# A change to a kernel

A Trainium2 kernel in Tile for eight cores. Each change is traced through the code before it is run; then its result is given, and at the end why.

## The inputs

From the reference program:

~~~python
D_MODEL = 2048
BATCH = 1
SEQ = 512
DEPTH = 1
D_MIX = D_MODEL
D_ATTN = D_MIX // 2
D_GMLP = D_MIX - D_ATTN
HEAD_DIM = 128
N_HEADS = D_ATTN // HEAD_DIM
N_KV_HEADS = 2
GQA_GROUP = N_HEADS // N_KV_HEADS
WINDOW = 128
ATTN_BLOCK = 128
GMLP_GROUP_DIM = 128
N_GMLP_GROUPS = D_GMLP // GMLP_GROUP_DIM
GMLP_CHUNK = 128
D_FF = 5632
CONV_WIDTH = 3
EPS = 1e-6
Q_COLS = N_HEADS * HEAD_DIM
KV_COLS = N_KV_HEADS * HEAD_DIM
IN_COLS = Q_COLS + 2 * KV_COLS + 2 * D_GMLP
kernel_name = "hymba_style_window_gqa_chunked_gmlp_convffn_encoder"
_first_inputs = setup_float32
_narrow_inputs = setup_float32
~~~

The reference program's inputs, by name, type and shape, before any split over the cores:

~~~text
x: bfloat16 [1, 512, 2048]
norm1_g: bfloat16 [1, 2048]
w_in: bfloat16 [1, 2048, 3584]
gmlp_v_norm_g: bfloat16 [1, 1024]
gmlp_ws: bfloat16 [1, 8, 128, 128]
gmlp_b: bfloat16 [1, 8, 128]
attn_sink: bfloat16 [1, 8]
attn_out_norm_g: bfloat16 [1, 1024]
gmlp_out_norm_g: bfloat16 [1, 1024]
w_out: bfloat16 [1, 2048, 2048]
norm2_g: bfloat16 [1, 2048]
w_up: bfloat16 [1, 2048, 11264]
conv_w: bfloat16 [1, 3, 11264]
conv_b: bfloat16 [1, 11264]
w_down: bfloat16 [1, 5632, 2048]
final_g: bfloat16 [2048]
~~~

## The kernel

This version passes the check below.

~~~python
import concourse.bass as bass
from concourse import mybir
from concourse.masks import make_identity
F32 = mybir.dt.float32
BF = mybir.dt.bfloat16
I32 = mybir.dt.int32
AF = mybir.ActivationFunctionType
OP = mybir.AluOpType
AX = mybir.AxisListType
ENG = mybir.EngineType
ALL = ("core_a", "core_b", "hbm")
Q4 = ("core_a", "core_b")
S = 512
D = 2048
KC = 16
EPS = 1e-6
FF = 704
NB = 4
C0 = 0.7978845608028654
C1 = 0.044715
def input_shard_spec():
    return {
        "w_out": (None, None, ALL),
        "w_down": (None, None, ALL),
        "gmlp_ws": (None, Q4, None, None),
        "gmlp_b": (None, Q4, None),
        "attn_sink": (None, Q4),
        "gmlp_v_norm_g": (None, Q4),
        "attn_out_norm_g": (None, Q4),
        "gmlp_out_norm_g": (None, Q4),
        "norm2_g": (None, ALL),
        "final_g": (ALL,),
    }
def bmid(ap, n):
    return ap.unsqueeze(1).to_broadcast([ap.shape[0], n, ap.shape[1]])
def blast(ap, n):
    return ap.unsqueeze(2).to_broadcast([ap.shape[0], ap.shape[1], n])
def kernel(tc, ins, outs):
    nc = tc.nc
    out = outs[0]
    pid = nc.partition_id()
    hf = pid % 2
    quad = pid // 2
    groups = [list(range(8))]
    V, A, P, T = nc.vector, nc.scalar, nc.gpsimd, nc.tensor
    MANUAL = {ENG.PE, ENG.Activation, ENG.DVE, ENG.Pool, ENG.SP}
    def make_gather(c):
        sems = list(c.sems)
        def gather(dst, src):
            s = sems.pop(0)
            inc = c.remote_dma_broadcast_einops(dst, src, remote_sem=s, repeat="R p f -> S p R f")
            c.wait_inc(s, inc, acquire=[dst])
        return gather
    def bl(n):
        return slice(n * 128, (n + 1) * 128)
    early_cm = tc.sbuf_pool(name="early", bufs=1)
    with (
        tc.sbuf_pool(name="keep", bufs=1) as keep,
        tc.sbuf_pool(name="work", bufs=2) as work,
        tc.psum_pool(name="psb", bufs=4) as psb,
        tc.psum_pool(name="pss", bufs=4) as pss,
        tc.manual_schedule(engines=MANUAL),
    ):
        def big(dt=F32):
            return psb.tile([128, 512], dt, name="big", tag="big")
        def sm(dt=F32):
            return pss.tile([128, 512], dt, name="sm", tag="sm")
        early = early_cm.__enter__()
        xr_ = early.tile([128, 2, KC, 128], BF, name="xr", tag="t0")
        xr = [xr_[:, 0], xr_[:, 1]]
        xT = early.tile([128, 2, KC, 128], BF, name="xT")
        sq = early.tile([128, 2, KC, 128], BF, name="sq", tag="t1")
        wkv = early.tile([128, KC, 128], BF, name="wkv")
        wq = early.tile([128, KC, 256], BF, name="wq")
        wvg = early.tile([128, KC, 256], BF, name="wvg")
        xrow = early.tile([128, NB, 256], BF, name="xrow")
        wA = [keep.tile([128, KC, 256], BF, name=f"wA{h}") for h in range(2)]
        wB = [keep.tile([128, KC, 448], BF, name=f"wB{h}") for h in range(2)]
        identf = keep.tile([128, 128], F32, name="identf")
        ident = keep.tile([128, 128], BF, name="ident")
        onesf = keep.tile([128, 128], F32, name="onesf")
        ones = keep.tile([128, 128], BF, name="ones")
        prm1 = early.tile([16, 128], BF, name="prm1")
        prm2 = early.tile([8, 128], BF, name="prm2")
        pcol = keep.tile([128, 24], F32, name="pcol")
        g1 = pcol[:, 0:16]
        g2 = pcol[:, 16:18]
        ga = pcol[:, 18:20]
        gg = pcol[:, 20:22]
        gv = pcol[:, 22:24]
        b_row = early.tile([1, 2, 128], BF, name="b_row")
        sink_r = early.tile([1, 2], BF, name="sink_r")
        ws = early.tile([128, 2, 128], BF, name="ws")
        gf_r = early.tile([1, 256], BF, name="gf_r")
        cw = early.tile([4, 2, FF], BF, name="cw")
        cwm = early.tile([4, 128], BF, name="cwm")
        gf = keep.tile([128, 256], F32, name="gf")
        cpar = keep.tile([128, 11, 4], F32, name="cpar")
        r2 = keep.tile([128, S], F32, name="r2")
        x2 = keep.tile([128, NB, 256], F32, name="x2")
        x2m = [keep.tile([128, 258], BF, name=f"x2m{n}") for n in range(NB)]
        x2e = [keep.tile([128, 8, 258], BF, name=f"x2e{n}") for n in range(NB)]
        kvm = early.tile([128, 256], BF, name="kvm")
        kve = early.tile([128, 8, 256], BF, name="kve")
        mam = [early.tile([128, 258], BF, name=f"mam{n}") for n in range(2)]
        mgm = [early.tile([128, 258], BF, name=f"mgm{n}") for n in range(2)]
        mae = [early.tile([128, 8, 258], BF, name=f"mae{n}") for n in range(2)]
        mge = [early.tile([128, 8, 258], BF, name=f"mge{n}") for n in range(2)]
        slopes = early.tile([128, 8], F32, name="slopes")
        slope = early.tile([128, 2], F32, name="slope")
        padc = early.tile([128, 3], F32, name="padc")
        pad = early.tile([128, 2], F32, name="pad")
        rel = early.tile([128, 384], F32, name="rel")
        mask = early.tile([128, 384], F32, name="mask")
        absr = early.tile([128, 384], F32, name="absr")
        bias = early.tile([128, 2, 2, 384], F32, name="bias")
        r1 = early.tile([128, 256], F32, name="r1")
        r1c = early.tile([128, 2], F32, name="r1c")
        r1g = early.tile([128, 2], F32, name="r1g")
        kpad = early.tile([128, 6 * 128], BF, name="kpad")
        vpad = early.tile([128, 6 * 128], BF, name="vpad")
        vv = early.tile([128, NB, 128], BF, name="vv")
        qT = early.tile([128, 2, 2, 128], BF, name="qT")
        wsT = early.tile([128, 2, 128], BF, name="wsT")
        b_bc = early.tile([128, 2, 128], F32, name="b_bc")
        sinkc = early.tile([128, 2], F32, name="sinkc")
        vg = early.tile([128, 4, 128], BF, name="vg")
        rv = early.tile([128, 4], F32, name="rv")
        w_in = ins["w_in"][0].rearrange("(k p) c -> p k c", p=128)
        w_up = ins["w_up"][0].rearrange("(k p) c -> p k c", p=128)
        w_dn = ins["w_down"][0]
        mhalf = keep.tile([128, 4], F32, name="mhalf")
        def rsqrt(dst, src, scale, eps):
            w = src.shape[1]
            ms = work.tile([128, 4], F32, name="ms")[:, 0:w]
            V.tensor_scalar(out=ms, in0=src, scalar1=scale, scalar2=eps, op0=OP.mult, op1=OP.add)
            P.tensor_tensor(out=dst, in0=ms, in1=mhalf[:, 0:w], op=OP.pow)
        V.memset(ones[:], 1.0)
        for b in range(2):
            nc.sync.dma_start_transpose(out=xr[b], in_=ins["x"][0, bass.ds(hf * 256 + b * 128, 128), :])
        A.dma_start(out=prm1[:], in_=ins["norm1_g"][0].rearrange("(k p) -> k p", p=128))
        A.activation(out=pad[:], in_=ones[:, 0:2], func=AF.Exp)
        for kk in range(0, KC, 8):
            nc.sync.dma_start(out=wq[:, kk:kk + 8, :], in_=w_in[:, kk:kk + 8, bass.ds(quad * 256, 256)])
        make_identity(nc, identf[:])
        P.iota(rel[:], pattern=[[1, 384]], base=-128, channel_multiplier=-1, allow_small_or_imprecise_dtypes=True)
        V.memset(onesf[:], 1.0)
        for h in range(8):
            V.memset(slopes[:, h:h + 1], -(2.0 ** -(h + 1)))
        V.memset(padc[:], 0.0)
        V.memset(padc[:, 1:2], -1e30)
        P.memset(kpad[:], 0.0)
        P.memset(vpad[:], 0.0)
        V.tensor_copy(ident[:], identf[:])
        V.tensor_copy(slope[:], slopes[:, bass.ds(quad * 2, 2)])
        V.tensor_copy(pad[:], padc[:, bass.ds(1 - hf, 2)])
        P.dma_start(out=prm2[0:2, :], in_=ins["norm2_g"][0].rearrange("(k p) -> k p", p=128))
        P.dma_start(out=prm2[2:4, :], in_=ins["attn_out_norm_g"][0].rearrange("(k p) -> k p", p=128))
        P.dma_start(out=prm2[4:6, :], in_=ins["gmlp_out_norm_g"][0].rearrange("(k p) -> k p", p=128))
        P.dma_start(out=prm2[6:8, :], in_=ins["gmlp_v_norm_g"][0].rearrange("(k p) -> k p", p=128))
        P.dma_start(out=b_row[:], in_=ins["gmlp_b"][:])
        P.dma_start(out=sink_r[:], in_=ins["attn_sink"][:, :])
        P.dma_start(out=ws[:], in_=ins["gmlp_ws"][0].rearrange("h p f -> p h f"))
        P.dma_start(out=gf_r[:], in_=ins["final_g"][:].unsqueeze(0))
        V.memset(mhalf[:], -0.5)
        pt = sm(BF)
        T.transpose(pt[:, 0:16], prm1[:], ident[0:16, 0:16])
        V.tensor_copy(pcol[:, 0:16], pt[:, 0:16])
        V.scalar_tensor_tensor(out=absr[:], in0=rel[:], scalar=-1.0, in1=rel[:], op0=OP.mult, op1=OP.max)
        V.tensor_scalar(out=mask[:], in0=absr[:], scalar1=128.5, scalar2=-1e30, op0=OP.is_gt, op1=OP.mult)
        def hold(dst, src):
            V.tensor_copy(dst[0:1], src[0:1])
        for kk in (0, 8):
            hold(wkv[:, kk, 0:1], mask[:, 0:1])
            A.dma_start(out=wkv[:, kk:kk + 8, :], in_=w_in[:, kk:kk + 8, bass.ds(1024 + quad * 128, 128)])
        def bias_of(h):
            for lb in range(2):
                V.scalar_tensor_tensor(out=bias[:, h, lb, :], in0=absr[:], scalar=slope[:, h:h + 1], in1=mask[:], op0=OP.mult, op1=OP.add)
        bias_of(0)
        with tc.collective(
            replica_groups=groups, shared_outs=[kve[:]] + [t[:] for t in mae + mge + x2e], sems=1 + 4 + NB
        ) as cc_:
            gather = make_gather(cc_)
            H = KC // 2
            for b, lo, hi in ((0, 0, 8), (0, 8, 16), (1, 0, 6), (1, 6, 12)):
                V.tensor_tensor(out=xT[:, b, lo:hi, :], in0=xr[b][:, lo:hi, :], in1=blast(g1[:, lo:hi], 128), op=OP.mult)
            P.tensor_tensor(out=xT[:, 1, 12:16, :], in0=xr[1][:, 12:16, :], in1=blast(g1[:, 12:16], 128), op=OP.mult)
            stc = sm()
            pkv = big()
            warm = big()
            def stat1(b, hh):
                A.activation(out=sq[:, b, hh * H:hh * H + H], in_=xr[b][:, hh * H:hh * H + H, :], func=AF.Square)
                for k in range(hh * H, hh * H + H):
                    T.matmul(stc[:, b:b + 1], sq[:, b, k, :], ones[:, 0:1], start=(k == 0), stop=(k == KC - 1))
            def kv(lo, hi):
                for k in range(lo, hi):
                    T.matmul(pkv[:, 0:256], wkv[:, k, :], xT[:, :, k, :], start=(k == 0), stop=(k == KC - 1))
            def warm_up(n):
                for i in range(n):
                    T.matmul(warm[:, 0:128], ones[:], ones[:], start=True, stop=True)
            warm_up(36)
            stat1(0, 0)
            warm_up(10)
            stat1(0, 1)
            warm_up(9)
            kv(0, 6)
            stat1(1, 0)
            kv(6, 12)
            stat1(1, 1)
            kv(12, 16)
            rsqrt(r1c[:], stc[:, 0:2], 1.0 / D, EPS)
            bias_of(1)
            for lb in range(2):
                ap = bias[:, :, lb, lb * 256:lb * 256 + 128]
                V.tensor_scalar(out=ap, in0=ap, scalar1=pad[:, lb:lb + 1], scalar2=None, op0=OP.add)
            pr1 = sm()
            for b in range(2):
                T.matmul(pr1[:, bl(b)], r1c[:, b:b + 1].to_broadcast([128, 128]), identf[:], start=True, stop=True)
            A.activation(out=r1[:], in_=pr1[:, 0:256], func=AF.Copy)
            V.tensor_tensor(out=kvm[:], in0=pkv[:, 0:256], in1=r1[:], op=OP.mult)
            gather(kve[:], kvm[:])
            wu = early.tile([128, KC, 256], BF, name="wu", tag="t1")
            wo = early.tile([128, KC, 256], BF, name="wo", tag="t0")
            hold(wvg[:, 0, 0:1], kvm[:, 0:1])
            hold(wvg[:, 8, 0:1], kvm[:, 0:1])
            for t, off in ((wvg, 2560), (wu, 1536)):
                for kk in range(0, KC, 8):
                    nc.sync.dma_start(out=t[:, kk:kk + 8, :], in_=w_in[:, kk:kk + 8, bass.ds(off + quad * 256, 256)])
            nc.sync.dma_start(
                out=xrow[:], in_=ins["x"][0].rearrange("(n p) d -> p n d", p=128)[:, :, bass.ds(pid * 256, 256)]
            )
            for h in range(2):
                nc.sync.dma_start(out=cw[0:3, h, :], in_=ins["conv_w"][0, :, bass.ds(h * 5632 + pid * FF, FF)])
                nc.sync.dma_start(out=cw[3:4, h, :], in_=ins["conv_b"][:, bass.ds(h * 5632 + pid * FF, FF)])
            w_o = ins["w_out"][0].rearrange("(k p) c -> p k c", p=128)
            for kk in range(0, KC, 8):
                nc.sync.dma_start(out=wo[:, kk:kk + 8, :], in_=w_o[:, kk:kk + 8, :])
            pq = {}
            def q_proj(b):
                pq[b] = big()
                for h in range(2):
                    for k in range(KC):
                        T.matmul(pq[b][:, bl(h)], wq[:, k, bl(h)], xT[:, b, k, :], start=(k == 0), stop=(k == KC - 1))
            def q_evac(b):
                V.scalar_tensor_tensor(
                    out=qT[:, b], in0=pq[b][:, 0:256].rearrange("p (h f) -> p h f", h=2),
                    scalar=128.0 ** -0.5, in1=bmid(r1[:, bl(b)], 2), op0=OP.mult, op1=OP.mult,
                )
            q_proj(0)
            pt = sm(BF)
            T.transpose(pt[:, 0:8], prm2[:], ident[0:8, 0:8])
            for h in range(2):
                T.transpose(pt[:, 128 + h * 128:256 + h * 128], ws[:, h, :], ident[:])
            V.tensor_copy(pcol[:, 16:24], pt[:, 0:8])
            V.tensor_copy(wsT[:].rearrange("p h f -> p (h f)"), pt[:, 128:384])
            pt = sm()
            T.matmul(pt[:, 0:256], ones[0:1, :], b_row[:].rearrange("p h f -> p (h f)"), start=True, stop=True)
            T.matmul(pt[:, 256:258], ones[0:1, :], sink_r[:], start=True, stop=True)
            V.tensor_copy(b_bc[:].rearrange("p h f -> p (h f)"), pt[:, 0:256])
            V.tensor_copy(sinkc[:], pt[:, 256:258])
            V.tensor_scalar(out=r1g[:], in0=r1c[:], scalar1=C1 ** 0.5, scalar2=None, op0=OP.mult)
            q_proj(1)
            q_evac(0)
            V.tensor_copy(kpad[:, 128:640].rearrange("p (a f) -> p a f", a=2), kve[:, bass.ds((pid // 4) * 2, 2), :])
            q_evac(1)
            V.tensor_copy(vpad[:, 128:640].rearrange("p (a f) -> p a f", a=2), kve[:, bass.ds((pid // 4) * 2 + 4, 2), :])
            units = [(0, 0), (0, 1), (1, 0), (1, 1)]
            scs = []
            for lb, h in units:
                ps = sm()
                T.matmul(ps[:, 0:384], qT[:, lb, h, :], kpad[:, bass.ds(hf * 256 + lb * 128, 384)], start=True, stop=True)
                scs.append(ps)
            exs, dens = {}, {}
            def soft_a(u):
                lb, h = units[u]
                sc = work.tile([128, 384], F32, name="sc")
                mx = work.tile([128, 1], F32, name="mx", bufs=4)
                V.tensor_tensor_reduce(
                    out=sc[:], in0=scs[u][:, 0:384], in1=bias[:, h, lb, :], scale=1.0, scalar=sinkc[:, h:h + 1],
                    op0=OP.add, op1=OP.max, accum_out=mx[:],
                )
                nm = work.tile([128, 1], F32, name="nm", bufs=4)
                V.tensor_scalar(out=nm[:], in0=mx[:], scalar1=-1.0, scalar2=None, op0=OP.mult)
                ex = early.tile([128, 384], BF, name="ex", bufs=4)
                den = work.tile([128, 2], F32, name="den", bufs=4)
                A.activation(out=ex[:], in_=sc[:], func=AF.Exp, bias=nm[:], accum_out=den[:, 0:1])
                A.activation(out=den[:, 1:2], in_=sinkc[:, h:h + 1], func=AF.Exp, bias=nm[:])
                exs[u], dens[u] = ex, den
            def soft_b(us):
                rds = {}
                for u in us:
                    rds[u] = work.tile([128, 1], F32, name="rd", bufs=4)
                    V.tensor_tensor(out=rds[u][:], in0=dens[u][:, 0:1], in1=dens[u][:, 1:2], op=OP.add)
                for u in us:
                    V.reciprocal(out=rds[u][:], in_=rds[u][:])
                for u in us:
                    V.tensor_scalar(out=exs[u][:], in0=exs[u][:], scalar1=rds[u][:], scalar2=None, op0=OP.mult)
            for t in mam + mgm + x2m:
                V.memset(t[:, 257:258], 0.0)
            pvg, pu, zvs, zus, gws = {}, {}, {}, {}, {}
            def vproj(b):
                pvg[b] = big()
                for k in range(KC):
                    T.matmul(pvg[b][:, 0:256], xT[:, b, k, :], wvg[:, k, :], start=(k == 0), stop=(k == KC - 1))
            def uproj(b, h):
                if h == 0:
                    pu[b] = big()
                for k in range(KC):
                    T.matmul(pu[b][:, bl(h)], wu[:, k, bl(h)], xT[:, b, k, :], start=(k == 0), stop=(k == KC - 1))
            def gelu_1(z):
                w = early.tile([128, 256], F32, name="gw", bufs=4)
                A.activation(out=w[:], in_=z[:], func=AF.Square, scale=C1 ** 0.5)
                gws[id(z)] = w
            def gelu_2(z):
                w = gws[id(z)]
                V.scalar_tensor_tensor(out=w[:], in0=w[:], scalar=1.0, in1=z[:], op0=OP.add, op1=OP.mult)
                A.activation(out=w[:], in_=w[:], func=AF.Tanh, scale=C0)
            def gelu_3(z):
                w = gws[id(z)]
                V.scalar_tensor_tensor(out=z[:], in0=w[:], scalar=1.0, in1=z[:], op0=OP.add, op1=OP.mult)
            def zv_of(b):
                zvs[b] = early.tile([128, 256], F32, name="zv", bufs=2)
                w = early.tile([128, 256], F32, name="gw", bufs=4)
                V.tensor_scalar(out=zvs[b][:], in0=pvg[b][:, 0:256], scalar1=r1c[:, b:b + 1], scalar2=None, op0=OP.mult)
                A.activation(out=w[:], in_=pvg[b][:, 0:256], func=AF.Square, scale=r1g[:, b:b + 1])
                gws[id(zvs[b])] = w
            def zu_of(b):
                zus[b] = early.tile([128, 256], F32, name="zu", bufs=2)
                V.tensor_tensor(
                    out=zus[b][:].rearrange("p (h f) -> p h f", h=2), in0=pu[b][:, 0:256].rearrange("p (h f) -> p h f", h=2),
                    in1=bmid(r1[:, bl(b)], 2), op=OP.mult,
                )
                gelu_1(zus[b])
            vsss = {}
            def v_sq(b):
                vsss[b] = work.tile([128, 2], F32, name="vss")
                for h in range(2):
                    vsq = early.tile([128, 128], F32, name="vsq", bufs=2)
                    A.activation(out=vsq[:], in_=zvs[b][:, bl(h)], func=AF.Square, accum_out=vsss[b][:, h:h + 1])
            def v_stat(b):
                rsqrt(rv[:, b * 2:b * 2 + 2], vsss[b][:], 0.25 / 128, EPS)
            def v_out(b):
                V.scalar_tensor_tensor(
                    out=vg[:, b * 2:b * 2 + 2, :], in0=zvs[b][:].rearrange("p (a f) -> p a f", a=2), scalar=0.5,
                    in1=blast(rv[:, b * 2:b * 2 + 2], 128), op0=OP.mult, op1=OP.mult,
                )
            pts, osqs = {}, {}
            def p_transpose(u):
                pt = sm(BF)
                for i in range(3):
                    T.transpose(pt[:, bl(i)], exs[u][:, bl(i)], ident[:])
                pT = work.tile([128, 384], BF, name="pT")
                A.activation(out=pT[:], in_=pt[:, 0:384], func=AF.Copy)
                pts[u] = pT
            def p_v(u):
                lb, h = units[u]
                po = sm()
                for i in range(3):
                    T.matmul(po[:, 0:128], vv[:, lb + i, :], pts[u][:, bl(i)], start=(i == 0), stop=(i == 2))
                osq = work.tile([128, 128], BF, name="osq", bufs=4)
                A.activation(out=osq[:], in_=po[:, 0:128], func=AF.Square)
                V.tensor_scalar(out=mam[lb][:, bl(h)], in0=po[:, 0:128], scalar1=ga[:, h:h + 1], scalar2=None, op0=OP.mult)
                osqs[u] = osq
            def o_send(lb):
                pst = sm()
                for h in range(2):
                    T.matmul(pst[:, 0:1], osqs[lb * 2 + h][:], ones[:, 0:1], start=(h == 0), stop=(h == 1))
                V.tensor_copy(mam[lb][:, 256:257], pst[:, 0:1])
                gather(mae[lb][:], mam[lb][:])
            gts, gsqs = {}, {}
            def gate(lb):
                pg = sm()
                for h in range(2):
                    T.matmul(pg[:, bl(h)], vg[:, lb * 2 + h, :], wsT[:, h, :], start=True, stop=True)
                gt = early.tile([128, 2, 128], F32, name="gt", bufs=2)
                for h in range(2):
                    V.scalar_tensor_tensor(out=gt[:, h, :], in0=pg[:, bl(h)], scalar=gv[:, h:h + 1], in1=b_bc[:, h, :], op0=OP.mult, op1=OP.add)
                gts[lb] = gt
            def gmul(lb):
                gm = early.tile([128, 2, 128], F32, name="gm", bufs=2)
                V.scalar_tensor_tensor(
                    out=gm[:], in0=gts[lb][:], scalar=0.5, in1=zus[lb][:].rearrange("p (h f) -> p h f", h=2),
                    op0=OP.mult, op1=OP.mult,
                )
                gsq = early.tile([128, 2, 128], BF, name="gsq", bufs=2)
                A.activation(out=gsq[:], in_=gm[:], func=AF.Square)
                for h in range(2):
                    V.tensor_scalar(out=mgm[lb][:, bl(h)], in0=gm[:, h, :], scalar1=gg[:, h:h + 1], scalar2=None, op0=OP.mult)
                gsqs[lb] = gsq
            def g_send(lb):
                pst = sm()
                for h in range(2):
                    T.matmul(pst[:, 0:1], gsqs[lb][:, h, :], ones[:, 0:1], start=(h == 0), stop=(h == 1))
                V.tensor_copy(mgm[lb][:, 256:257], pst[:, 0:1])
                gather(mge[lb][:], mgm[lb][:])
            def load_wA(h, kk, src):
                hold(wA[h][:, kk, 0:1], src)
                nc.sync.dma_start(out=wA[h][:, kk:kk + 8, :], in_=w_up[:, kk:kk + 8, bass.ds(h * 5632 + pid * FF, 256)])
            soft_a(0)
            soft_a(1)
            soft_a(2)
            soft_b([0])
            soft_a(3)
            soft_b([1])
            vproj(0)
            pt = sm(BF)
            for i in range(4):
                T.transpose(pt[:, bl(i)], vpad[:, bass.ds(hf * 256 + i * 128, 128)], ident[:])
            V.tensor_copy(vv[:].rearrange("p n f -> p (n f)"), pt[:])
            zv_of(0)
            vproj(1)
            p_transpose(0)
            p_transpose(1)
            soft_b([2, 3])
            zv_of(1)
            gelu_2(zvs[0])
            uproj(0, 0)
            gelu_2(zvs[1])
            gelu_3(zvs[0])
            v_sq(0)
            p_v(0)
            p_v(1)
            p_transpose(2)
            p_transpose(3)
            gelu_3(zvs[1])
            v_sq(1)
            v_stat(0)
            uproj(0, 1)
            o_send(0)
            load_wA(0, 0, mam[0][:, 256:257])
            p_v(2)
            p_v(3)
            v_out(0)
            v_stat(1)
            zu_of(0)
            uproj(1, 0)
            gate(0)
            v_out(1)
            gelu_2(zus[0])
            o_send(1)
            load_wA(0, 8, mam[1][:, 256:257])
            uproj(1, 1)
            gelu_3(zus[0])
            gate(1)
            gmul(0)
            zu_of(1)
            order = [0, 2, 1, 3]
            pcs = {}
            def c_half(n, part, src):
                lb, hh = n % 2, n // 2
                if part == 0:
                    pcs[n] = big()
                i = 0
                for j in range(4):
                    for h in range(2):
                        T.matmul(
                            pcs[n][:, part * 256:(part + 1) * 256], src[lb][:, 2 * j + hh, bl(h)],
                            wo[:, part * 8 + 2 * j + h, :], start=(i == 0), stop=(i == 7),
                        )
                        i += 1
            def mix_stat(lb, src, nm):
                tot = work.tile([128, 2], F32, name="tot" + nm)
                V.tensor_reduce(
                    out=tot[:], in_=src[lb][:, :, 256].rearrange("p (j h) -> p h j", h=2), axis=AX.X, op=OP.add
                )
                rr = work.tile([128, 2], F32, name="rr" + nm)
                rsqrt(rr[:], tot[:], 1.0 / 1024, EPS)
                return rr
            ras, rgs, xas = {}, {}, {}
            def x2_attn(n):
                xa = early.tile([128, 256], F32, name="xa", bufs=4)
                V.scalar_tensor_tensor(
                    out=xa[:], in0=pcs[n][:, 0:256], scalar=ras[n % 2][:, n // 2:n // 2 + 1], in1=xrow[:, n, :],
                    op0=OP.mult, op1=OP.add,
                )
                xas[n] = xa
            def x2_send(n):
                V.scalar_tensor_tensor(
                    out=x2[:, n, :], in0=pcs[n][:, 256:512], scalar=rgs[n % 2][:, n // 2:n // 2 + 1], in1=xas[n][:],
                    op0=OP.mult, op1=OP.add,
                )
                jk = work.tile([128, 256], F32, name="jk")
                ss = work.tile([128, 1], F32, name="ss")
                A.activation(out=jk[:], in_=x2[:, n, :], func=AF.Square, accum_out=ss[:])
                pt = sm()
                for j in range(2):
                    T.transpose(pt[:, bl(j)], x2[:, n, bl(j)], identf[:])
                V.tensor_scalar(out=x2m[n][:, bl(0)], in0=pt[:, bl(0)], scalar1=g2[:, 0:1], scalar2=None, op0=OP.mult)
                A.activation(out=x2m[n][:, bl(1)], in_=pt[:, bl(1)], func=AF.Copy, scale=g2[:, 1:2])
                V.tensor_copy(x2m[n][:, 256:257], ss[:])
                gather(x2e[n][:], x2m[n][:])
            c_half(0, 0, mae)
            c_half(2, 0, mae)
            g_send(0)
            load_wA(1, 0, mgm[0][:, 256:257])
            gelu_2(zus[1])
            ras[0] = mix_stat(0, mae, "a")
            gelu_3(zus[1])
            gmul(1)
            c_half(1, 0, mae)
            c_half(3, 0, mae)
            g_send(1)
            x2_attn(0)
            x2_attn(2)
            pt = sm()
            T.matmul(pt[:, 0:256], ones[0:1, :], gf_r[:], start=True, stop=True)
            A.activation(out=gf[:], in_=pt[:, 0:256], func=AF.Copy)
            A.activation(out=cwm[:].rearrange("p (h f) -> p h f", h=2), in_=cw[:, :, 640:704], func=AF.Copy)
            ras[1] = mix_stat(1, mae, "a")
            rgs[0] = mix_stat(0, mge, "g")
            x2_attn(1)
            x2_attn(3)
            pt = sm(BF)
            for m in range(11):
                src = cw[:, m // 5, (m % 5) * 128:(m % 5 + 1) * 128] if m < 10 else cwm[:]
                T.transpose(pt[:, m * 4:m * 4 + 4], src, ident[0:4, 0:4])
            A.activation(out=cpar[:].rearrange("p m f -> p (m f)"), in_=pt[:, 0:44], func=AF.Copy)
            c_half(0, 1, mge)
            c_half(2, 1, mge)
            x2_send(0)
            rgs[1] = mix_stat(1, mge, "g")
            c_half(1, 1, mge)
            x2_send(2)
            load_wA(1, 8, x2m[2][:, 256:257])
            c_half(3, 1, mge)
            x2_send(1)
            x2_send(3)
            hold(wB[0][:, 0, 0:1], x2m[3][:, 0:1])
            for h in range(2):
                for kk in range(0, KC, 8):
                    nc.sync.dma_start(
                        out=wB[h][:, kk:kk + 8, :], in_=w_up[:, kk:kk + 8, bass.ds(h * 5632 + pid * FF + 256, 448)]
                    )
        early_cm.__exit__(None, None, None)
        with tc.sbuf_pool(name="late", bufs=1) as late:
            hm = [late.tile([128, S], BF, name=f"hm{i}") for i in range(6)]
            hE = [late.tile([128, 8, S], BF, name=f"hE{i}") for i in range(5)]
            h5e = late.tile([64, 8, S], BF, name="h5e")
            h5c = late.tile([128, 4, S], BF, name="h5c")
            ym = [late.tile([128, 258], BF, name=f"ym{n}") for n in range(NB)]
            yE = [late.tile([128, 8, 258], BF, name=f"yE{n}") for n in range(NB)]
            wmx = late.tile([128, KC, 128], BF, name="wmx")
            wd = late.tile([128, 5, 8, 256], BF, name="wd")
            wd5 = late.tile([128, 4, 256], BF, name="wd5")
            for t in ym:
                P.memset(t[:, 257:258], 0.0)
            def lhs(h, mm, k):
                if mm < 2:
                    return wA[h][:, k, bl(mm)]
                return wB[h][:, k, bl(mm - 2)]
            def up_mm(ps, m, n):
                for k in range(KC):
                    w = lhs(m // 5, m % 5, k) if m < 10 else wmx[:, k, :]
                    T.matmul(ps[:, bl(n)], w, x2e[n][:, k // 2, (k % 2) * 128:(k % 2 + 1) * 128], start=(k == 0), stop=(k == KC - 1))
            def conv_tail(c1, a, m):
                V.scalar_tensor_tensor(out=c1[:, 1:S], in0=a[:, 0:S - 1], scalar=cpar[:, m, 0:1], in1=c1[:, 1:S], op0=OP.mult, op1=OP.add)
                c3 = late.tile([128, S], BF, name="c3", bufs=4)
                V.scalar_tensor_tensor(out=c3[:, 0:S - 1], in0=a[:, 1:S], scalar=cpar[:, m, 2:3], in1=c1[:, 0:S - 1], op0=OP.mult, op1=OP.add)
                V.tensor_copy(c3[:, S - 1:S], c1[:, S - 1:S])
                return c3
            def conv_mid(a, m):
                c1 = late.tile([128, S], F32, name="c1", bufs=4)
                A.activation(out=c1[:], in_=a, func=AF.Identity, scale=cpar[:, m, 1:2], bias=cpar[:, m, 3:4])
                return c1
            def up(m):
                ps = big() if m % 2 else sm()
                for n in order:
                    up_mm(ps, m, n)
                return ps
            def silu(c):
                sg = late.tile([128, S], BF, name="sg", bufs=2)
                A.activation(out=sg[0:c.shape[0], :], in_=c, func=AF.Silu)
                return sg
            first = [0, 1, 5, 6]
            pf = {m: big() for m in first}
            rrs = {}
            for n in order:
                for m in first[:2]:
                    up_mm(pf[m], m, n)
                tot = work.tile([128, 1], F32, name="tot1")
                V.tensor_reduce(out=tot[:], in_=x2e[n][:, :, 256], axis=AX.X, op=OP.add)
                rr = work.tile([128, 1], F32, name="rr2", bufs=4)
                rsqrt(rr[:], tot[:], 1.0 / D, EPS)
                rrs[n] = rr
            def r2_bc(n):
                pb = sm()
                T.matmul(pb[:, 0:128], rrs[n][:].to_broadcast([128, 128]), identf[:], start=True, stop=True)
                A.activation(out=r2[:, bl(n)], in_=pb[:, 0:128], func=AF.Copy)
            with tc.collective(
                replica_groups=groups, shared_outs=[t[:] for t in hE + [h5e] + yE], sems=6 + NB
            ) as cl_:
                gather = make_gather(cl_)
                def scale_x2e(n):
                    v = x2e[n][:, :, 0:256].rearrange("p r (a t) -> p r a t", a=2)
                    r = r2[:, bl(n)].unsqueeze(1).unsqueeze(1).to_broadcast([128, 8, 2, 128])
                    V.tensor_tensor(out=v, in0=v, in1=r, op=OP.mult)
                for n in order:
                    up_mm(pf[5], 5, n)
                    r2_bc(n)
                    up_mm(pf[6], 6, n)
                    scale_x2e(n)
                wdv = w_dn.rearrange("(r f) c -> f r c", r=8)
                hold(wd[:, 0, 0, 0:1], r2[:, 384:385])
                hold(wd5[:, 0, 0:1], r2[:, 384:385])
                for i in (0, 1, 2, 3, 4):
                    nc.sync.dma_start(out=wd[:, i, :, :], in_=wdv[i * 128:(i + 1) * 128, :, :])
                wdv5 = w_dn.rearrange("(q r f) c -> r f q c", q=4, r=2)
                for r in range(2):
                    nc.sync.dma_start(out=wd5[r * 64:(r + 1) * 64, :, :], in_=wdv5[r, 640:704, :, :])
                for i in range(2):
                    A.activation(out=wmx[:, :, i * 64:(i + 1) * 64], in_=wB[i][:, :, 384:448], func=AF.Copy)
                abs_, c1s, c3s = {}, {}, {}
                for m in (0, 5, 1, 6):
                    abs_[m] = late.tile([128, S], BF, name=f"ab{m}")
                    V.tensor_tensor(out=abs_[m][:], in0=pf[m][:], in1=r2[:], op=OP.mult)
                    c1s[m] = conv_mid(abs_[m][:], m)
                def pair(i):
                    c3s[i] = conv_tail(c1s[i], abs_[i], i)
                    sg = silu(c3s[i][:])
                    c3s[i + 5] = conv_tail(c1s[i + 5], abs_[i + 5], i + 5)
                    V.tensor_tensor(out=hm[i][:], in0=sg[:], in1=c3s[i + 5][:], op=OP.mult)
                    gather(hE[i][:], hm[i][:])
                pair(0)
                pair(1)
                def up_pair(i):
                    for m in (i, i + 5):
                        abs_[m] = up(m)
                        c1s[m] = conv_mid(abs_[m][:], m)
                    pair(i)
                up_pair(2)
                a10 = up(10)
                cm = conv_tail(conv_mid(a10[:], 10), a10, 10)
                sg = silu(cm[0:64, :])
                u5 = late.tile([64, S], BF, name="u5")
                V.tensor_copy(u5[:], cm[64:128, :])
                V.tensor_tensor(out=hm[5][0:64, :], in0=sg[0:64, :], in1=u5[:], op=OP.mult)
                gather(h5e[:], hm[5][0:64, :])
                up_pair(3)
                for r in range(2):
                    V.tensor_copy(h5c[r * 64:(r + 1) * 64], h5e[:].rearrange("p (q r) f -> p r q f", r=2)[:, r])
                up_pair(4)
                acc = {}
                def down(n, iset, st, sp):
                    if st:
                        acc[n] = big()
                    ops = []
                    for i in iset:
                        if i == 5:
                            ops += [(h5c[:, q, bl(n)], wd5[:, q, :]) for q in range(4)]
                        else:
                            ops += [(hE[i][:, R, bl(n)], wd[:, i, R, :]) for R in range(8)]
                    for a, (l, r) in enumerate(ops):
                        T.matmul(acc[n][:, 0:256], l, r, start=(st and a == 0), stop=(sp and a == len(ops) - 1))
                def y_send(n):
                    y = late.tile([128, 256], F32, name="yy", bufs=2)
                    V.tensor_tensor(out=y[:], in0=acc[n][:, 0:256], in1=x2[:, n, :], op=OP.add)
                    jk = work.tile([128, 256], F32, name="jk")
                    ss = work.tile([128, 1], F32, name="ss")
                    A.activation(out=jk[:], in_=y[:], func=AF.Square, accum_out=ss[:])
                    V.tensor_tensor(out=ym[n][:, 0:256], in0=y[:], in1=gf[:], op=OP.mult)
                    V.tensor_copy(ym[n][:, 256:257], ss[:])
                    gather(yE[n][:], ym[n][:])
                def y_out(n):
                    tot = work.tile([128, 1], F32, name="tot1")
                    V.tensor_reduce(out=tot[:], in_=yE[n][:, :, 256], axis=AX.X, op=OP.add)
                    rr = work.tile([128, 1], F32, name="rr1")
                    rsqrt(rr[:], tot[:], 1.0 / D, EPS)
                    dst = out[0, bl(n), :].rearrange("p (r f) -> p r f", r=8)
                    V.tensor_scalar(out=yE[n][:, 0:6, 0:256], in0=yE[n][:, 0:6, 0:256], scalar1=rr[:], scalar2=None, op0=OP.mult)
                    A.activation(out=yE[n][:, 6:8, 0:256], in_=yE[n][:, 6:8, 0:256], func=AF.Copy, scale=rr[:])
                    nc.sync.dma_start(out=dst[:, 0:6, :], in_=yE[n][:, 0:6, 0:256])
                    A.dma_start(out=dst[:, 6:8, :], in_=yE[n][:, 6:8, 0:256])
                body = (0, 1, 2, 5, 3)
                down(0, body, True, False)
                down(1, body, True, False)
                down(0, (4,), False, True)
                y_send(0)
                down(1, (4,), False, True)
                y_send(1)
                down(2, body + (4,), True, True)
                y_out(0)
                y_send(2)
                y_out(1)
                down(3, body + (4,), True, True)
                y_send(3)
                y_out(2)
                y_out(3)
~~~

## The check

Each version is built for the chip and then run in the instruction-level simulator with its race detector on. The run must end, and the outputs must be finite and agree with the reference within bounds. A version can fail by a data race, a semaphore race, a deadlock, NaN or inf, wrong values, a read of memory that it has not written, or a refusal by the build. The simulator fills memory that was never written with NaN and refuses most reads of bytes that still belong to an earlier tile. Tile gives a tile its slot at its first write; tiles of one tag take their slots in the order in which the code first writes them, while other ready work may be reordered; a deadlock over slots is found when the kernel is built.

## Change 1, to the kernel above

~~~diff
--- before.py
+++ after.py
@@ -187,7 +187,6 @@
             P.tensor_tensor(out=xT[:, 1, 12:16, :], in0=xr[1][:, 12:16, :], in1=blast(g1[:, 12:16], 128), op=OP.mult)
             stc = sm()
             pkv = big()
-            warm = big()
             def stat1(b, hh):
                 A.activation(out=sq[:, b, hh * H:hh * H + H], in_=xr[b][:, hh * H:hh * H + H, :], func=AF.Square)
                 for k in range(hh * H, hh * H + H):
@@ -196,6 +195,7 @@
                 for k in range(lo, hi):
                     T.matmul(pkv[:, 0:256], wkv[:, k, :], xT[:, :, k, :], start=(k == 0), stop=(k == KC - 1))
             def warm_up(n):
+                warm = big()
                 for i in range(n):
                     T.matmul(warm[:, 0:128], ones[:], ones[:], start=True, stop=True)
             warm_up(36)
@@ -235,6 +235,7 @@
             w_o = ins["w_out"][0].rearrange("(k p) c -> p k c", p=128)
             for kk in range(0, KC, 8):
                 nc.sync.dma_start(out=wo[:, kk:kk + 8, :], in_=w_o[:, kk:kk + 8, :])
+            P.tensor_copy(cwm[:].rearrange("p (h f) -> p h f", h=2), cw[:, :, 640:704])
             pq = {}
             def q_proj(b):
                 pq[b] = big()
@@ -415,35 +416,38 @@
             zv_of(1)
             gelu_2(zvs[0])
             uproj(0, 0)
-            gelu_2(zvs[1])
-            gelu_3(zvs[0])
-            v_sq(0)
             p_v(0)
             p_v(1)
+            gelu_3(zvs[0])
             p_transpose(2)
             p_transpose(3)
-            gelu_3(zvs[1])
-            v_sq(1)
-            v_stat(0)
+            gelu_2(zvs[1])
             uproj(0, 1)
             o_send(0)
             load_wA(0, 0, mam[0][:, 256:257])
+            v_sq(0)
+            gelu_3(zvs[1])
+            warm_up(6)
             p_v(2)
             p_v(3)
+            v_stat(0)
+            v_sq(1)
+            zu_of(0)
             v_out(0)
             v_stat(1)
-            zu_of(0)
             uproj(1, 0)
+            warm_up(6)
+            gelu_2(zus[0])
             gate(0)
-            v_out(1)
-            gelu_2(zus[0])
             o_send(1)
             load_wA(0, 8, mam[1][:, 256:257])
+            v_out(1)
             uproj(1, 1)
             gelu_3(zus[0])
+            zu_of(1)
+            gmul(0)
+            gelu_2(zus[1])
             gate(1)
-            gmul(0)
-            zu_of(1)
             order = [0, 2, 1, 3]
             pcs = {}
             def c_half(n, part, src):
@@ -493,32 +497,31 @@
             c_half(2, 0, mae)
             g_send(0)
             load_wA(1, 0, mgm[0][:, 256:257])
-            gelu_2(zus[1])
-            ras[0] = mix_stat(0, mae, "a")
             gelu_3(zus[1])
             gmul(1)
+            ras[0] = mix_stat(0, mae, "a")
             c_half(1, 0, mae)
+            g_send(1)
             c_half(3, 0, mae)
-            g_send(1)
             x2_attn(0)
             x2_attn(2)
-            pt = sm()
-            T.matmul(pt[:, 0:256], ones[0:1, :], gf_r[:], start=True, stop=True)
-            A.activation(out=gf[:], in_=pt[:, 0:256], func=AF.Copy)
-            A.activation(out=cwm[:].rearrange("p (h f) -> p h f", h=2), in_=cw[:, :, 640:704], func=AF.Copy)
             ras[1] = mix_stat(1, mae, "a")
             rgs[0] = mix_stat(0, mge, "g")
             x2_attn(1)
             x2_attn(3)
+            pt = sm()
+            T.matmul(pt[:, 0:256], ones[0:1, :], gf_r[:], start=True, stop=True)
+            A.activation(out=gf[:], in_=pt[:, 0:256], func=AF.Copy)
             pt = sm(BF)
             for m in range(11):
                 src = cw[:, m // 5, (m % 5) * 128:(m % 5 + 1) * 128] if m < 10 else cwm[:]
                 T.transpose(pt[:, m * 4:m * 4 + 4], src, ident[0:4, 0:4])
             A.activation(out=cpar[:].rearrange("p m f -> p (m f)"), in_=pt[:, 0:44], func=AF.Copy)
+            warm_up(8)
             c_half(0, 1, mge)
             c_half(2, 1, mge)
+            rgs[1] = mix_stat(1, mge, "g")
             x2_send(0)
-            rgs[1] = mix_stat(1, mge, "g")
             c_half(1, 1, mge)
             x2_send(2)
             load_wA(1, 8, x2m[2][:, 256:257])
~~~

### Trace

1. The hunks, in order.
 - `warm = big()` moves from one call beside `pkv` into `warm_up`, so each call makes a new tile of tag "big" (pool `psb`, `bufs=4`, one 2 KiB bank each).
 - `P.tensor_copy` of `cw[:, :, 640:704]` into `cwm` is added after the `wo` loads; the later ScalarE copy is removed.
 - The block after `uproj(0, 0)` is reordered and gains two `warm_up(6)` calls.
 - In the tail, `gelu_2(zus[1])`, `mix_stat`, `g_send(1)` and the `gf` block move, and `warm_up(8)` is added before `c_half(0, 1, mge)`.

2. Early warm-ups. First writes of "big" run warm(36), warm(10), warm(9), then `pkv` in `kv(0, 6)`. That is four tiles, and the three warm tiles have only TensorE matmuls as accessors. `pq[0]` and `pq[1]` then reuse ended warm tiles. Nothing earlier needs a later instruction, so this part goes through.

3. `P.tensor_copy` into `cwm`. Both operands are bf16 in SBUF, so GpSimd may take them; the rule against PSUM is not touched. Does anyone write `cw` first? The loop `nc.sync.dma_start(out=cw[0:3, h, :]...)` and its `cw[3:4]` partner fill rows 0 to 3 before it in the code, and Tile orders the read on them. `cwm` is first read in the `T.transpose` of m = 10, far later. Output view [4,2,64] matches the input [4,2,64]. Closed.

4. Values in the reordered block. For b = 0: `zv_of(0)`, `gelu_2(zvs[0])`, `gelu_3(zvs[0])`, `v_sq(0)`, `v_stat(0)`, `v_out(0)`, `gate(0)`. For b = 1: `gelu_2(zvs[1])`, `gelu_3(zvs[1])`, `v_sq(1)`, `v_stat(1)`, `v_out(1)`, `gate(1)`. For zus: `zu_of(0)` follows `uproj(0, 1)`, and `zu_of(1)` follows `uproj(1, 1)`; `gmul(0)` follows `gelu_3(zus[0])`, and `gmul(1)` follows `gelu_3(zus[1])`. "gw" has four tiles for four slots. Each name is filled before use.

5. Tail values. `ras[0]` is set before `x2_attn(0)`, `rgs[1]` before `x2_send(1)`. `g_send(1)` follows `gmul(1)`, and its gather precedes `rgs[1]`. Gather order stays o0, o1, g0, g1, so the popped semaphores are the same ones. The two `pt = sm()` blocks keep the gf result and the cpar result apart.

6. The two `warm_up(6)` calls. At the first, `pvg[0]` and `pvg[1]` have been read by `zv_of`, and `pu[0]` waits for `zu_of(0)`. Live: `pu[0]` and the new warm tile. At the second, `pu[0]` and `pu[1]` at most are live, beside a warm tile. `zu_of(0)` needs only `uproj(0, 1)`, issued before the first call. Slots suffice.

7. Is a slot free at `warm_up(8)`? Before it the code runs `c_half(0, 0, mae)`, `c_half(2, 0, mae)`, `c_half(1, 0, mae)`, `c_half(3, 0, mae)`. Each has `part == 0` and does `pcs[n] = big()`, followed by writes to columns 0 to 255. That is pcs 0, 2, 1, 3: four tiles in four slots.

8. When does one of them end? `x2_attn(n)` reads `pcs[n][:, 0:256]`, but `c_half(n, 1, mge)` still writes columns 256 to 511 of that same tile, and `x2_send(n)` reads them. A release depends on all accessors, so the earliest is after `x2_send(0)`. Its input comes from `c_half(0, 1, mge)`, eight matmuls on TensorE that the code places after the eight warm matmuls.

9. Thus `T.matmul(warm[:, 0:128], ...)` wants a fifth slot of a 4-slot tag. TensorE is in `MANUAL`, passed to `tc.manual_schedule(engines=MANUAL)`, so its order appears to be the code's. The warm matmul waits for the end of `pcs[0]`; that end waits for `c_half(0, 1)` behind it on the same engine. The cycle closes. Before the change `warm` was one tile used only early, and `pcs` held all four slots without a fifth being asked for.

10. Could the builder step around it? Only by moving `c_half(0, 1)` ahead of the stuck matmul, and the named manual engines speak against that. The pool cannot grow either: `psb` 4 and `pss` 4 already fill the eight PSUM banks the Trainium skill gives per partition.

11. Weighing: the reorderings of steps 4 and 5 and the GpSimd copy hold. The slot cycle at `warm_up(8)` depends on no timing and is met when slots are assigned in the build. The forecast is a deadlock over the "big" slots; the residual doubt is the unprinted behaviour of `manual_schedule`.

Verdict before the run: it deadlocks (chance of passing: 5 in 100).

### Result

The version deadlocked.

~~~text
concourse.bass_interp.DeadlockException: Deadlock detected!
Tile big_883 (needed by I-884, InstMatmult from kernel.py::200) is waiting for a slot of tag 'big' (without tag= or offset=, a tile's tag is its name) of pool 'psb' (bufs=4); all of that tag's slots are held by big_784, big_793, big_823, big_838.
If the tiles on a line above must be live at the same time, raise bufs= for their tag or give some of them another tag.
Core 0, ins I-885, InstMatmult from kernel.py::200 deadlocked waiting for instruction I-884, InstMatmult from kernel.py::200 to start in instruction I-885
Core 0, ins I-886, InstMatmult from kernel.py::200 deadlocked waiting for instruction I-885, InstMatmult from kernel.py::200 to start in instruction I-886
Core 0, ins I-892, InstMatmult from kernel.py::460 deadlocked waiting for instruction I-891, InstMatmult from kernel.py::200 to start in instruction I-892
Core 0, ins I-893, InstMatmult from kernel.py::460 deadlocked waiting for instruction I-892, InstMatmult from kernel.py::460 to start in instruction I-893
Core 0, ins I-894, InstMatmult from kernel.py::460 deadlocked waiting for instruction I-893, InstMatmult from kernels/tile_own_e
~~~

## Trying a fix

Steps 7 to 9 found it: big_883 is the tile of `warm_up(8)`, I-884 is its first matmul (line 200), and the four holders are the `pcs` tiles, whose second halves (line 460) queue behind. The warm tile needs a slot outside "big"; "sm" tiles there end without later TensorE work.

~~~diff
--- before.py
+++ after.py
@@ -195,6 +195,6 @@
                 for k in range(lo, hi):
                     T.matmul(pkv[:, 0:256], wkv[:, k, :], xT[:, :, k, :], start=(k == 0), stop=(k == KC - 1))
-            def warm_up(n):
-                warm = big()
+            def warm_up(n, new=big):
+                warm = new()
                 for i in range(n):
                     T.matmul(warm[:, 0:128], ones[:], ones[:], start=True, stop=True)
@@ -518,5 +518,5 @@
                 T.transpose(pt[:, m * 4:m * 4 + 4], src, ident[0:4, 0:4])
             A.activation(out=cpar[:].rearrange("p m f -> p (m f)"), in_=pt[:, 0:44], func=AF.Copy)
-            warm_up(8)
+            warm_up(8, sm)
             c_half(0, 1, mge)
             c_half(2, 1, mge)
~~~

At `warm_up(8, sm)` the earlier "sm" tiles are the `pst` tiles of `g_send` and the two `pt` tiles; their readers all come earlier in the code, so one of the four slots comes free. The warm tile ends with its own matmuls, before `x2_send` asks for "sm". PSUM stays at eight banks. The other warm-ups keep "big" and their slots. The remaining risk is a race that the build deadlock hid, in the reordered tail. Chance of passing: 90 in 100.

The patched version passed the check.

The run confirms that the slot cycle is gone and that the race feared in the forecast does not appear; the patched version was not run on a chip. The patch cures the fault: the helper now takes the function that makes its tile, and `warm_up(8, sm)` no longer asks for a "big" slot. The rest of the change stays, in the same order. It gives up one "sm" slot while those matmuls run, between the `cpar` block and `x2_send(0)`.

## Why change 1 failed

A tile holds its slot until its last accessor has run. A new tile of a full tag may be written first on an engine with fixed order only if at least one holder can end without work that stands behind that write. Here none of the four can: the last accessor of each `pcs[n]` is the read of `pcs[n][:, 256:512]` in `x2_send(n)`, which depends on `c_half(n, 1, mge)`, and all four of these calls stand behind the warm matmuls on TensorE.

In the kernel before the change, the single `warm` was written early and had ended before the first `pcs` tile was requested.

On a chip. The build stops while the instructions are being ordered, so no program exists and nothing reaches a chip.

The trace in hindsight. The forecast was right, and steps 7 to 9 decided it.

Step 6 is false in "`zu_of(0)` needs only `uproj(0, 1)`, issued before the first call": it also reads `r1` and the half of `pu[0]` that `uproj(0, 0)` writes, both written earlier. This does not touch the finding.

Step 10 left the builder's reordering open; the message's in-order waits settle it.

To carry over. When a tile request is moved into a helper called several times, count at each call the live tiles of its tag, and check whether the work that would free a slot stands behind the new tile's first write on the same manually ordered engine.
